# A change to a kernel

A Trainium2 kernel in raw Bass. Each change is traced through the code before it is run; then its result is given, and at the end why.

## The inputs

From the reference program:

~~~python
D_MODEL = 1024
BATCH = 1
SEQ = 256
DEPTH = 1
PLE_DIM = 256
EPS = 1e-6
GLA_HEADS = 4
GLA_DK = D_MODEL // 2 // GLA_HEADS
GLA_DV = D_MODEL // GLA_HEADS
GLA_RANK = 16
GLA_TAU = 16.0
GLA_CHUNK = 64
GLA_QK_W = GLA_HEADS * GLA_DK
GLA_V_W = GLA_HEADS * GLA_DV
ATT_GROUPS = ((128, 1), (512, 4), (2048, 16))
ATT_HEADS_PER_GROUP = 4
ATT_HEAD_DIM = 128
N_ATT_GROUPS = len(ATT_GROUPS)
N_ATT_HEADS = N_ATT_GROUPS * ATT_HEADS_PER_GROUP
ATT_W = ATT_HEADS_PER_GROUP * ATT_HEAD_DIM
ATT_BLOCK = 128
REL_BUCKETS = 32
REL_MAX_DIST = 2048
D_FF = 4 * D_MODEL
NEG_INF = -1e30
SPLIT_SIZES = (GLA_QK_W, GLA_QK_W, GLA_V_W, GLA_V_W, GLA_RANK,
               N_ATT_GROUPS * 3 * ATT_W, 2 * D_MODEL)
IN_COLS = sum(SPLIT_SIZES)
DEPTH_2 = 2
CHUNK = 64
N_MIXERS = 2
N_CONV_LAYERS = (DEPTH_2 + 1) // 2
N_MLA_LAYERS = DEPTH_2 // 2
D_FF_2 = 2816
FFN_RES_WEIGHT = 0.5
CONV_WIDTH = 31
N_HEADS = 8
QK_NOPE = 128
QK_ROPE = 64
V_HEAD = 128
Q_LORA = 512
KV_LORA = 256
Q_BLOCK = 128
def setup_inputs(seed=0):
    out = dict(first_inputs(seed))
    for name, value in second_inputs(seed + 1).items():
        if name != "x":
            out[name + "_2"] = value
    return out
def setup_inputs(seed=0):
    import zlib
    import numpy as np
    out = dict(_drawn_inputs(seed))
    spreads = {}
    factors = {'ln1': 3.483,
     'b_a': 3.555,
     'gla_gn': 7.559,
     'ln2': 3.054,
     'ln3': 54.508,
     'ffn_norm1_2': 5.117,
     'mix_norm_2': 4.343,
     'ffn_norm2_2': 5.973,
     'conv_norm_2': 4.15,
     'mla_q_norm_2': 8.0,
     'mla_kv_norm_2': 8.0,
     'final_norm_2': 8.084}
    for name, (base, spread) in spreads.items():
        noise = np.random.default_rng([zlib.crc32(name.encode()), seed]).standard_normal(out[name].shape)
        drawn = base * np.exp(spread * noise) if base else spread * noise
        out[name] = __import__('jax').numpy.asarray(drawn.astype(out[name].dtype))
    for name, factor in factors.items():
        out[name] = (out[name] * factor).astype(out[name].dtype)
    return out
~~~

## The kernel

This version passes the check below. Parts that the changes do not touch are left out, as marked.

~~~python
from contextlib import ExitStack
import numpy as np
import concourse.bass as bass
from concourse import mybir
F32 = mybir.dt.float32
F32R = mybir.dt.float32r
BF16 = mybir.dt.bfloat16
I32 = mybir.dt.int32
ACT = mybir.ActivationFunctionType
ALU = mybir.AluOpType
AX_X = mybir.AxisListType.X
P = 128
D = 1024
T = 256
NT = T // P
NC = D // P
EPS = 1e-6
W = 256
RING = 8
# ... lines 20 to 48 left out
COPIES_ACT, COPIES_DVE, COPIES_POOL = COPIES[0:5], COPIES[5:12], COPIES[12:16]
SILENT = ("conv", "ffn1_up0", )
ATT_AT = {2: (64, 68, 72), 0: (32, 36, 44), 1: (40, 48, 56)}
GLA_AT = {("gla_k", 1): "z", ("gla_v", 0): "log", ("gla_v", 1): "cum", ("gla_v", 2): "q'", ("gla_v", 3): "kdec",
          ("att_q2", 0): "scores", ("att_q2", 1): "upd0", ("att_k2", 0): "upd2", ("att_k2", 1): "o",
# ... lines 54 to 59 stand in the diff
def bias_table():
    out = np.zeros((REL_BUCKETS + 1, ATT_G, BIAS_N), np.float32)
    exact = REL_BUCKETS // 2
    for g, (win, dil) in enumerate(ATT_GROUPS):
        for j in range(BIAS_N):
# ... lines 65 to 84 left out
def lin(const, coeff, i):
    return const if i is None or coeff == 0 else i * coeff + const
class Phase:
    def __init__(self, name, src, groups, kns, moving, evac, layout="F", width=W, loop=None):
        self.name, self.src, self.groups, self.kns = name, src, groups, kns
        self.moving, self.evac, self.layout, self.width, self.loop = moving, evac, layout, width, loop
        self.k0 = [sum(kns[:j]) for j in range(len(kns))]
    def segments(self):
        if self.loop is None:
            yield list(range(self.groups)), None
# ... lines 95 to 98 left out
        yield list(range(first + per * turns, self.groups)), None
    def halves(self, g):
        return self.name in WIDE and (g < self.groups - 1 or self.evac[0] in ("keep", "keep_tok"))
    def block(self, g, j):
        return self.block0 + g * len(self.kns) + j
def program(nc, a, out):
    with ExitStack() as ctx:
        def sb(name, shape, dt=F32):
            return ctx.enter_context(nc.sbuf_tensor(name, shape, dt))
        def sem(name):
            return ctx.enter_context(nc.semaphore(name))
# ... lines 110 to 113 left out
        raw_guard = nc.sbuf_tensor("raw", [P, RING, 4, 2, W], F32)
        raw = raw_guard.__enter__()
        raw_guard.__exit__(None, None, None)
        wsplit = sb("wsplit", [P, RING, 4, 2, W], F32R)
# ... lines 118 to 134 left out
        rstd_tok = sb("rstd_tok", [P, NT])
# ... lines 136 to 162 left out
        ps = ctx.enter_context(nc.psum_tensor("ps", [P, 2, 2, 512], F32))
# ... lines 164 to 167 left out
        def unit(u):
            return units(u)[:, 0, :]
# ... lines 170 to 176 left out
        def cols(ap, at=0, width=W):
# ... lines 178 to 197 left out
        phases = []
# ... lines 199 to 221 left out
        for kind, g in (("pg", 0), ("pg", 1), ("pp", 0), ("pp", 1), ("pg", 2), ("pp", 2), ("pg", 3), ("pp", 3)):
            if kind == "pg":
                add(f"w_pg{g}", cols(a["w_pg"][0], g * W), 1, K8, from_xa, ("func", ACT.Sigmoid, 2 * g))
            else:
                add(f"w_pp{g}", cols(a["w_pp"][0], g * W), 1, [2], from_parts(16), ("ple", g))
        def ffn(w, i, nxt):
            add(f"{w}_up{i}", pair_cols(a[f"{w}_w1_2"][i], a[f"{w}_w3_2"][i]), 2 * FF2 // W, K8,
                from_parts(22) if (w, i) == ("ffn1", 0) else from_xa, ("swiglu",), loop=(2, 4, 4))
            if nxt is None:
# ... lines 231 to 249 left out
        add("ukv_nope", lora(ukv, 0, NOPE, NOPE + VH, 2), 4, [2], from_parts(8), ("keep", 32))
        add("ukv_v", lora(ukv, NOPE, VH, NOPE + VH, 2), 4, [2], from_parts(8), ("keep_tok", 40), layout="T")
        add("w_o", cols(a["mla_w_o_2"][0]), 4, K8, from_parts(0), ("resid", 1.0, gn["ffn_norm2_2"] + 8))
        ffn("ffn2", 1, None)
        by = {p.name: p for p in phases}
        blocks, nblk, ngrp, ngate, nkept, nlow = [], 0, 0, 0, 0, 0
        GATES = {"func": 1, "swiglu": 0.5, "glu": 0.5}
        for p in phases:
# ... lines 258 to 263 stand in the diff
            blocks += [(p, g, j) for g in range(p.groups) for j in range(len(p.kns))]
        moving, made = {}, 0
        for name, n in (("w_in", 8), ("ogla", 8), ("oatt", 4), ("mix", 8), ("mlp1", 8), ("mlp2", 32), ("w_pg", 8),
                        ("ple", 2), ("ffn1_up0", 8), ("ffn1_down0", 22), ("pw1", 8), ("conv", 8), ("ffn2_up0", 8),
                        ("ffn2_down0", 22), ("ffn1_up1", 8), ("ffn1_down1", 22), ("mla_a", 8), ("cq", 4),
# ... lines 269 to 271 left out
        source = {**{f"y_gla{g}": "ogla" for g in range(4)}, **{f"y_att{g}": "oatt" for g in range(4)}, "w_out": "mix", **{f"w_pp{g}": "ple" for g in range(4)}, **{f"w_pg{g}": "w_pg" for g in range(4)}, "pw2": "conv", "mla_kr": "mla_a",
                  "uq_nope": "cq", "uq_rope": "cq", "ukv_nope": "ckv", "ukv_v": "ckv", "w_o": "omla"}
        for p in phases:
            p.ready = moving[source.get(p.name, p.name if p.name in moving else "w_in")]
        after = {"w_out": "mlp1", "mlp2": "w_pg", "pw2": "ffn2_up0", "ffn1_down0": "pw1", "ffn2_down0": "ffn1_up1",
                 "ffn1_down1": "mla_a", "w_o": "ffn2_up1"}
# ... lines 278 to 292 left out
        conv_last = ps[:, 1 - by["pw1"].group0 % 2, 0, 0:T]
        def conv_out(i, c):
            return conv_last if (i, c) == (3, 1) else misc[:, i, c * T:(c + 1) * T]
        conv_ss = ps[:, by["pw1"].group0 % 2, 0, T:T + NT]
        conv_r = ps[:, 1 - by["pw1"].group0 % 2, 0, T:2 * T]
# ... lines 298 to 308 left out
        turned_q = [unit(48 + h) for h in range(MLA_H)]
        turned_k = [unit(56), unit(57)]
        MARK_ROWS = ((P // 2, 3 * P // 4), (0, P // 4))
        x_tok = flat(44, 8).rearrange("p (t n) -> p t n", t=NT)
        out_tok = flat(52, 8).rearrange("p (t n) -> p t n", t=NT)
        gain_row = flat(60, 4)
        xrow = flat(0, 8).rearrange("p (t n) -> p t n", t=NT)
# ... lines 316 to 347 left out
        copied_dve = sem("copied_dve")
        copied_pool = sem("copied_pool")
        conv_w_ready = sem("conv_w_ready")
        half_squared = sem("half_squared")
        conv_w_dve = sem("conv_w_dve")
# ... lines 353 to 358 stand in the diff
        ready = sem("ready")
        gate_in = sem("gate_in")
        gate_out = sem("gate_out")
        new_x = sem("new_x")
        squared = sem("squared")
        summed = sem("summed")
        norm_sum = sem("norm_sum")
# ... lines 366 to 372 stand in the diff
        turned = sem("turned")
        x_high = sem("x_high")
        x_copied = sem("x_copied")
        s_ha = sem("s_ha")
        s_ln1 = sem("s_ln1")
# ... lines 378 to 390 left out
        name_steps("pe", ["ln1T"] + [f"xT{c}" for c in range(4)]
                   + ["rstd", "gainT", "ha", "rel", "z", "cum", "scores", "koutT", "upd0", "upd1", "upd2", "o", "oT", "att0.qk0", "att0.qk"]
                   + [n for h in range(3) for n in (f"att{h}.pT", f"att{h}.pv", f"att{h + 1}.qk0", f"att{h + 1}.qk")]
                   + ["att3.pT", "att3.pv", "pT", "tapsT", "conv0", "conv1", "conv2", "conv3a", "conv3", "convr", "rope_k", "rope_q0", "rope_q1", "ckv.tokT"]
                   + heads(("qk", 0), ("pT", 2), ("pv", 3)) + ["ffn2_up1.tokT", "xtok0", "xtok1"])
        name_steps("dv", ["ln1", "ss", "diag", "ha_w", "gain", "ha", "rel", "z", "abs", "log", "b", "blast", "gla_in", "attn"]
# ... lines 397 to 399 left out
                   + ["rope_k", "rope_q0", "rope_q1"]
# ... lines 401 to 407 left out
        def dv_did(e, n):
            e.wait_ge(s_dv, order["dv"][n])
        def ac_did(e, n):
            e.wait_ge(s_ac, order["ac"][n])
        def locate(s):
            return blocks[s]
        block = ctx.enter_context(nc.Block())
        @block.sync
        def _(sp):
            for half, landed_x in ((0, s_x), (1, s_x2)):
                at = slice(half * D // 2, (half + 1) * D // 2)
                sp.dma_start(flat(0, 8).rearrange("p (t n) -> p t n", t=NT)[:, :, at],
                             a["x"][0].rearrange("(t p) n -> p t n", p=P)[:, :, at]).then_inc(landed_x, 16)
            def load(p, g, j, s0, i, per):
                if p.name == "w_o" and g == 3 and j == 0:
                    sp.wait_ge(used, by["uq_nope"].block0)
                    sp.dma_start(gain_row, a["final_norm_2"].partition_broadcast(P)).then_inc(s_gain_row, 16)
                if s0 >= RING:
                    sp.wait_ge(used, lin(s0 - RING + 1, RING, i))
                kn = p.kns[j]
                if p.evac[0] in ("swiglu", "glu"):
                    where = (lin(g // 2, per // 2, i), g % 2)
                else:
                    where = lin(g, per, i)
                pieces = p.src(where, p.k0[j], kn)
                for c, n, src in pieces:
                    sp.dma_start(raw[:, s0 % RING, 0:kn, 1, c:c + n], src).then_inc(raw_landed[s0 % RING], 16)
            for p in phases:
                for groups, turns in p.segments():
                    if turns is None:
                        for g in groups:
                            for j in range(len(p.kns)):
                                load(p, g, j, p.block(g, j), None, 0)
                    else:
                        with sp.Fori(0, turns) as i:
                            for g in groups:
                                for j in range(len(p.kns)):
                                    load(p, g, j, p.block(g, j), i, len(groups))
# ... lines 446 to 450 left out
        landed, tally = [], [0] * RING
        for s, (p, g, j) in enumerate(blocks):
            tally[s % RING] += 16 * len(p.src((0, 0) if p.evac[0] in ("swiglu", "glu") else 0, 0, 1))
            landed.append(tally[s % RING])
        @block.tensor
        def _(pe):
            mm = nc.tensor.matmul
            def product_group(p, g, i, per, first, part=None):
                bank = (p.group0 + g) % 2
                if p.group0 + g >= 2 and (part is None or 0 in part):
                    pe.wait_ge(val_done, lin(p.group0 + g - 1, per, i))
                nk = sum(p.kns)
                for j in range(len(p.kns)) if part is None else part:
                    kn = p.kns[j]
                    s = p.block(g, j)
                    slot = s % RING
                    F = p.layout == "F"
                    def operands(kk, c):
                        mov, w = p.moving(p.k0[j] + kk), wsplit[:, slot, kk, :, :]
# ... lines 470 to 473 left out
                    def high(kk, c, end):
                        mov, w, wh, _, mh, _ = operands(kk, c)
                        still, both = (wh, mov) if F else (mh, w)
                        return mm(ps[:, bank, c, :], still, both.rearrange("p h t -> p (h t)"),
                                  start=p.k0[j] + kk == 0, stop=end, skip_group_check=True)
                    def low(kk, c, end):
                        _, _, wh, wl, mh, ml = operands(kk, c)
                        still, moves = (wl, mh) if F else (ml, wh)
                        return mm(ps[:, bank, c, T:2 * T], still, moves, start=False, stop=end, skip_group_check=True)
# ... lines 483 to 488 stand in the diff
                    if rows and j % 2 == 0:
# ... lines 490 to 512 stand in the diff
                            st, en = k == 0, k == nk - 1
                            if p.halves(g):
                                high(kk, c, False)
                                last = low(kk, c, en)
# ... lines 517 to 519 left out
                            for n, (still, moves) in enumerate(terms):
                                last = mm(ps[:, bank, c, 0:T], still, moves, start=st and n == 0, stop=en and n == 2,
                                          skip_group_check=True)
                    last.then_inc(used, 1)
# ... lines 524 to 527 left out
            def conv_sum(early):
                q = pairs["conv"][0]
                if early:
                    pe.wait_ge(val_done, by["pw1"].group0 + 7)
                    pe.wait_ge(summed, q + 3)
                for c in range(1 if early else 2):
# ... lines 534 to 538 left out
                    for t in range(NT):
# ... lines 540 to 543 left out
            def idle_products(n):
                for _ in range(n):
                    mm(ps[:, by["pw1"].group0 % 2, 1, 0:T], ones[:, :], cos[:, :], start=True, stop=True,
                       skip_group_check=True)
            def conv_factors():
                dv_did(pe, "convdiag")
                for t in range(NT):
# ... lines 551 to 563 left out
            for _ in range(5):
                transpose_to(ps[:, 1, 1, 0:P], ident[:, :])
            pe.wait_ge(s_ln1, 16)
            transpose_to(ps[:, 0, 0, 0:NC], gain_rows[0:NC, :], NC).then_inc(s_pe, 1)
# ... lines 568 to 674 left out
            def attend(name, step, ng, qk, value, masked=False, par=0):
# ... lines 676 to 700 left out
                if step == "pv":
                    ac_did(pe, f"{name}.pT")
                    o = misc[:, 3, 0:T] if ng > 1 else ps[:, 1 - by["w_o"].group0 % 2, par % 2, 0:T]
# ... lines 704 to 706 left out
                    for g in range(ng):
                        for t in range(NT):
# ... lines 709 to 712 left out
            def att_head(h, step):
                if step == "qk":
                    if h == 0:
                        pe.wait_ge(kept, by["att_v1"].kept0 + 2)
                        dv_did(pe, "og")
                if step == "pv" and h:
                    dv_did(pe, f"att{h - 1}.o")
                attend(f"att{h}", step, ATT_G, lambda g: [(unit(ATT_AT[g][0] + h), unit(ATT_AT[g][1] + h))],
                       lambda g, t: unit(ATT_AT[g][2] + 2 * (h // 2) + t)[:, (h % 2) * P:(h % 2) * P + P])
# ... lines 722 to 736 left out
            def key_turn():
                pe.wait_ge(kept, by["mla_kr"].kept0 + 1)
                mm(misc[:, 2, 0:T], ropec[:, 1:1 + P], plain[:, 6, :], start=True, stop=True).then_inc(s_pe, 1)
            def query_turns():
                pe.wait_ge(kept, by["uq_rope"].kept0 + 2)
# ... lines 742 to 746 left out
            def mla_head(h, step):
                if step == "qk" and h in (0, 4):
                    pe.wait_ge(turned, 2 + h // 4)
                if step == "qk" and h >= 2:
# ... lines 751 to 757 stand in the diff
                       lambda g: [(plain[:, 20 + h, :], plain[:, 32 + h, :]),
                                  (turned_q[h], turned_k[h % 2])],
                       lambda g, t: plain[:, 40 + 2 * (h // 2) + t, (h % 2) * P:(h % 2) * P + P],
                       masked=True, par=h)
# ... lines 762 to 767 left out
            for p in phases:
                for groups, turns in p.segments():
                    if turns is not None:
                        with pe.Fori(0, turns) as i:
                            for g in groups:
                                product_group(p, g, i, len(groups), False)
                        continue
                    for g in groups:
                        if p.name == "ukv_v" and g < 3:
# ... lines 777 to 803 left out
                        if p.name == "mlp2" and g == 0:
                            pe.wait_ge(s_p, 16)
                            for k in range(2):
                                for t in range(NT):
                                    last = transpose_to(misc[:, 0, k * T + t * P:k * T + (t + 1) * P],
                                                        unit(64 + t)[:, k * P:(k + 1) * P])
# ... lines 810 to 837 left out
        def _(act):
            act_fn = nc.scalar.activation
# ... lines 840 to 845 left out
            def load_table(func):
                act_fn(idle[0:1, :], ident[0:1, 0:1], func)
# ... lines 848 to 850 left out
            def round_block(p, g, j, s0, i):
                slot, kn = s0 % RING, p.kns[j]
                act.wait_ge(raw_landed[slot], lin(landed[s0], 16, i))
                nc.scalar.copy(wsplit[:, slot, 0:kn, 0, 0:p.width], raw[:, slot, 0:kn, 1, 0:p.width]
                               ).then_inc(hi_done, 1)
# ... lines 856 to 871 left out
            def take_lohalf(p, g, i, per):
                G = p.group0 + g
                act.wait_ge(used, lin(p.block(g, len(p.kns) - 1) + 1, RING if i is not None else 0, i))
                if G >= 2:
                    act.wait_ge(val_done, lin(G - 1, per, i))
                nc.scalar.copy(lohalf[:, G % 2, :, :], ps[:, G % 2, :, T:2 * T]).then_inc(lohalf_done, 1)
            def square_pair(name, c, src):
# ... lines 879 to 885 left out
                if name == "ln_f":
                    for k in range(2):
                        last = act_fn(sq[:, q % 2, k, :], src[:, k, :], ACT.Square,
                                      scale=gain_sq[:, 2 * c + k:2 * c + k + 1])
                    last.then_inc(squared, 1)
                else:
                    act_fn(sq[:, q % 2, :, :], src, ACT.Square).then_inc(squared, 1)
            def norm_step(name, features=D):
# ... lines 894 to 897 left out
                last = act_fn(root[:, :], conv_ss if name == "conv" else misc[:, 3, 0:T], ACT.Sqrt, bias=consts[:, 2:3] if name == "ln_f" else consts[:, 0:1], scale=1.0 / features)
                last.then_inc(norm_root, 1)
            def evacuate(p, g, i, per):
                kind = p.evac[0]
                if p.halves(g):
                    take_lohalf(p, g, i, per)
                if kind == "func":
                    n = p.gate0 + g
                    act.wait_ge(gate_in, n + 1)
                    act_fn(units(p.evac[2] + 2 * g, 2), t1[:, :, :], p.evac[1]).then_inc(gate_out, 1)
                if kind in ("swiglu", "glu") and g % 2 == 0:
                    n = p.gate0 + g // 2
                    act.wait_ge(gate_in, lin(n + 1, per // 2, i))
                    act_fn(gated[:, :, :], t1[:, :, :], ACT.Silu if kind == "swiglu" else ACT.Sigmoid
                           ).then_inc(gate_out, 1)
                if kind in ("resid", "ple"):
                    c = p.evac[1] if kind == "ple" else g
                    if kind == "ple":
                        act.wait_ge(new_x, new_x_at["ln_f"] + c + 1)
                        for k in (2 * c, 2 * c + 1):
                            last = act_fn(parts[:, 22 + k, 0, :], x[:, k, :], ACT.Copy, scale=gain_both[:, k:k + 1])
                        last.then_inc(ple_high, 1)
                    square_pair(pair_of[p.name], c, x[:, 2 * c:2 * c + 2, :])
                if kind == "out":
                    for t in range(NT):
                        act.wait_ge(new_tok, 2 * g + t + 1)
                        act_fn(sq[:, g % 2, t, :], x_tok[:, t, g * W:(g + 1) * W], ACT.Square,
# ... lines 925 to 941 stand in the diff
                    step(act_fn(flat(28, 4), flat(28, 4), ACT.Exp, scale=-1.0))
                    nc.scalar.activation(flat(28, 4), flat(28, 4), ACT.Ln, bias=1.0).then_inc(s_ac, 1)
                    settle()
                if k == "cum":
                    dv_did(act, "b")
                    act_fn(flat(40, 4), flat(36, 4), ACT.Exp)
                    act_fn(flat(44, 4), flat(36, 4), ACT.Exp, scale=-1.0).then_inc(s_ac, 1)
                    settle()
                    dv_did(act, "blast")
                    act_fn(blast[:, :], blast[:, :], ACT.Exp)
                    act_fn(flat(48, 4), flat(48, 4), ACT.Exp).then_inc(s_ac, 1)
                    settle()
                if k == "scores":
                    pe_did(act, "koutT")
                    dv_did(act, "gla_in")
                    nc.scalar.copy(flat(40, 4), misc_flat[:, 1024:2048]).then_inc(s_ac, 1)
                    settle()
                if k == "o":
                    pe_did(act, "o")
                    for n in range(8):
                        last = act_fn(unit(n), misc_flat[:, n * GLA_DV:(n + 1) * GLA_DV], ACT.Square,
# ... lines 963 to 965 left out
                    act_fn(stat[:, 8:16], stat[:, 0:8], ACT.Sqrt, bias=consts[:, 0:1], scale=1.0 / GLA_DV
                           ).then_inc(s_ac, 1)
                    settle()
            def attend(name, ng, what, par=0):
                l0, l1, p0, p1, st = softmax_places(ng, par)
                if what == "exp":
                    dv_did(act, f"{name}.max")
                    o0, o1 = logit_banks(ng, par) if ng == 1 else (l0, l1)
                    act_fn(l0, o0, ACT.Exp, bias=st[:, 2:3], accum_out=st[:, 4:5])
                    act_fn(l1, o1, ACT.Exp, bias=st[:, 3:4], accum_out=st[:, 5:6]).then_inc(s_ac, 1)
# ... lines 976 to 984 left out
            load_table(ACT.Sqrt)
            dv_did(act, "ln1")
            for c in range(4):
                if c >= 2:
                    round_block(*locate(c - 2), c - 2, None)
                pe_did(act, f"xT{c}")
                for k in (2 * c, 2 * c + 1):
                    last = act_fn(xa[:, k, 0, :], misc[:, c, (k % 2) * T:(k % 2 + 1) * T], ACT.Copy,
                                  scale=gain[:, k:k + 1])
                last.then_inc(x_high, 1)
            round_block(*locate(2), 2, None)
# ... lines 996 to 1001 left out
            round_block(*locate(3), 3, None)
            copy_input(1)
            dv_did(act, "ss")
            act_fn(root_tok[:, :], half_tok[:, :], ACT.Sqrt, bias=consts[:, 0:1], scale=1.0 / D).then_inc(s_ac, 1)
            settle()
            round_block(*locate(4), 4, None)
            copy_input(2)
            copy_input(3)
            def angles():
                dv_did(act, "trig")
                act_fn(sin[:, :], gained[:, 0, :], ACT.Sin, scale=0.5)
# ... lines 1013 to 1018 stand in the diff
                            for g in groups:
                                for j in range(len(p.kns)):
                                    ahead(p, g, j, i)
                                evacuate(p, g, i, len(groups))
                        continue
                    for g in groups:
                        for j in range(len(p.kns)):
# ... lines 1026 to 1034 left out
                        if p.name == "w_pg0":
                            dv_did(act, "lnf_gain")
                            act_fn(gain_sq[:, :], gain_sq[:, :], ACT.Sqrt, bias=consts[:, 0:1]).then_inc(s_ac, 1)
                            settle()
                            load_table(ACT.Sigmoid)
                        if p.name == "ffn1_up0" and g == 18:
                            norm_step("ffn1_up0")
                        if p.name == "gates" and g % 2 == 1:
                            attend(f"att{g // 2}", ATT_G, "exp")
                        if p.name == "pw1" and g in (2, 4, 6):
# ... lines 1045 to 1054 stand in the diff
                            angles()
                        if p.name == "mla_a" and g == 2:
                            norm_step("cq", Q_LORA)
                        if p.name == "ukv_v" and g < 3:
                            attend(f"mla{g}", 1, "exp", g)
# ... lines 1060 to 1064 left out
                if p.name == "pw1":
# ... lines 1066 to 1069 left out
                    load_table(ACT.Sqrt)
                    pe_did(act, "conv3a")
                    act_fn(sq[:, q % 2, 0, :], conv_out(3, 0), ACT.Square).then_inc(half_squared, 1)
                    pe_did(act, "conv3")
                    act_fn(sq[:, q % 2, 1, :], conv_out(3, 1), ACT.Square).then_inc(squared, 1)
                    act.wait_ge(norm_sum, norms["conv"] + 1)
                    act_fn(root_tok[:, :], conv_ss, ACT.Sqrt, bias=consts[:, 0:1], scale=1.0 / D).then_inc(norm_root, 1)
                    for i in range(4):
                        for c in (2 * i, 2 * i + 1):
                            dv_did(act, "convn0a" if c == 0 else f"convn{i}")
                            at = GAIN_AT["conv_norm_2"] + c
                            last = act_fn(plain[:, c, :], plain[:, c, :], ACT.Silu, scale=gain[:, at:at + 1])
# ... lines 1082 to 1089 left out
                if p.name == "ukv_v":
# ... lines 1091 to 1094 left out
            dv_did(act, "outsum")
            act_fn(root_tok[:, :], half_tok[:, :], ACT.Sqrt, bias=consts[:, 0:1], scale=1.0 / D).then_inc(s_ac, 1)
            dv_did(act, "out")
            for h in range(2):
                part = out_tok[:, 1, h * D // 2:(h + 1) * D // 2]
                act_fn(part, part, ACT.Copy, scale=rstd_tok[:, 1:2]).then_inc(scaled_act, 1)
                act.wait_ge(scaled_act, h + 1)
                act.dma_start(out[0][P:T, h * D // 2:(h + 1) * D // 2], part).then_inc(s_out, 16)
        @block.vector
        def _(v):
# ... lines 1105 to 1109 left out
            def step(ins):
                mine[0] += 1
                ins.then_inc(dve, 1)
                v.wait_ge(dve, lin(mine[0], loop[1], loop[0]))
# ... lines 1114 to 1116 left out
            def keep(p, g, ins):
                ins.then_inc(kept, 1)
                v.wait_ge(kept, p.kept0 + g + 1)
            def rest_block(p, g, j, s0, i):
                slot, kn = s0 % RING, p.kns[j]
                v.wait_ge(hi_done, lin(s0 + 1, RING, i))
                TT(wsplit[:, slot, 0:kn, 1, 0:p.width], raw[:, slot, 0:kn, 1, 0:p.width],
                   wsplit[:, slot, 0:kn, 0, 0:p.width].bitcast(F32), ALU.subtract).then_inc(lo_done, 1)
# ... lines 1125 to 1131 stand in the diff
                    rest_block(p, o // len(p.kns), o % len(p.kns), s, i)
            def split_gained(dst, src, at, n, gain=gain):
                for c in range(n):
                    ins = TS(dst[:, c, 0, :], src[:, c, :], gain[:, at + c:at + c + 1], None, ALU.mult)
                step(ins)
                for c in range(n):
                    STT(dst[:, c, 1, :], src[:, c, :], gain[:, at + c:at + c + 1], dst[:, c, 0, :].bitcast(F32),
                        ALU.mult, ALU.subtract).then_inc(ready, 1)
                halves[0] += n
            def after_split():
                if halves[0]:
                    v.wait_ge(ready, lin(halves[0], halves[1], loop[0]))
            def split(dst, src, n):
                step(vec.tensor_copy(dst[:, :, 0, :], src))
                TT(dst[:, :, 1, :], src, dst[:, :, 0, :].bitcast(F32), ALU.subtract).then_inc(ready, n)
# ... lines 1147 to 1151 left out
            def evacuate(p, g, i, per):
                kind, nch, G = p.evac[0], p.width // P, p.group0 + g
                r2 = bcast(rstd[:, :], nch)
                total = ps[:, G % 2, 0:nch, 0:T]
                def taken():
                    if not p.halves(g):
                        v.sem_inc(val_done, 1)
                if p.halves(g):
                    v.wait_ge(lohalf_done, lin(p.low0 + g + 1, per, i))
                    after_split()
                    TT(val[:, :, :], total, lohalf[:, G % 2, :, :], ALU.add).then_inc(val_done, 1)
                    v.wait_ge(val_done, lin(G + 1, per, i))
                    total = val[:, :, :]
                else:
                    v.wait_ge(used, lin(p.block(g, len(p.kns) - 1) + 1, RING if i is not None else 0, i))
                    after_split()
                if kind == "keep":
                    r = rstd2 if p.name in ("ukv_nope",) else rstd
                    scale = p.evac[2] if len(p.evac) > 2 else 1.0
                    keep(p, g, STT(units(p.evac[1] + 2 * g, nch), total, scale, bcast(r[:, :], nch),
# ... lines 1172 to 1194 left out
                if kind in ("swiglu", "glu") and g % 2 == 0:
                    n = p.gate0 + g // 2
                    v.wait_ge(gate_out, lin(n, per // 2, i))
                    TT(t1[:, :, :], total, r2, ALU.mult).then_inc(gate_in, 1)
                    v.wait_ge(gate_in, lin(n + 1, per // 2, i))
                    taken()
                if kind in ("swiglu", "glu") and g % 2 == 1:
# ... lines 1202 to 1205 left out
                    v.wait_ge(gate_out, lin(n + 1, per // 2, i))
# ... lines 1207 to 1231 left out
                if kind == "times":
                    v.wait_ge(gate_out, by["gates"].gate0 + 8)
# ... lines 1234 to 1259 left out
                if kind == "resid":
                    xs = x[:, 2 * g:2 * g + 2, :]
                    if p.name == "mlp2" or "_down" in p.name:
# ... lines 1263 to 1266 left out
                        STT(xs, val[:, :, :], p.evac[1], xs, ALU.mult, ALU.add).then_inc(new_x, 1)
                        v.wait_ge(new_x, new_x_at[pair_of[p.name]] + g + 1)
                    else:
                        STT(xs, total, p.evac[1], xs, ALU.mult, ALU.add).then_inc(new_x, 1)
# ... lines 1271 to 1276 left out
                if kind == "ple":
                    c = p.evac[1]
                    v.wait_ge(gate_out, by[f"w_pg{c}"].gate0 + 1)
# ... lines 1280 to 1286 left out
            def ple_rest(c):
                v.wait_ge(ple_high, c + 1)
                for k in (2 * c, 2 * c + 1):
                    STT(parts[:, 22 + k, 1, :], x[:, k, :], gain_both[:, k:k + 1], parts[:, 22 + k, 0, :].bitcast(F32),
                        ALU.mult, ALU.subtract).then_inc(ready, 1)
                halves[0] += 2
            def conv_weights(c):
                if c == 0:
                    v.wait_ge(const_ready, 1)
                    v.wait_ge(used, by["ffn1_down0"].block0)
# ... lines 1297 to 1328 left out
            def gla_step(k):
# ... lines 1330 to 1380 left out
                if k in ("og0", "og1"):
                    if k == "og0":
                        v.wait_ge(gate_out, by["hr"].gate0 + 4)
# ... lines 1384 to 1426 left out
            def rope_queries(n):
                pe_did(v, f"rope_q{n}")
                v.wait_ge(turned, n + 1)
# ... lines 1430 to 1442 left out
            def low_input(c):
                v.wait_ge(x_high, c + 1)
                after_split()
                for k in (2 * c, 2 * c + 1):
                    STT(xa[:, k, 1, :], misc[:, c, (k % 2) * T:(k % 2 + 1) * T], gain[:, k:k + 1],
                        xa[:, k, 0, :].bitcast(F32), ALU.mult, ALU.subtract).then_inc(ready, 1)
# ... lines 1449 to 1488 left out
            for p in phases:
                if p.name == "pw1":
                    v.wait_ge(used, p.block0)
                for groups, turns in p.segments():
                    if turns is not None:
# ... lines 1494 to 1496 left out
                        with v.Fori(0, turns) as i:
                            loop[:] = [i, per_turn]
                            for g in groups:
                                for j in range(len(p.kns)):
                                    ahead(p, g, j, i)
                                evacuate(p, g, i, len(groups))
# ... lines 1503 to 1508 left out
                    for g in groups:
# ... lines 1510 to 1512 left out
                        for j in range(len(p.kns)):
                            if p.name in ("w_pg1", "w_pg2", "w_pg3") and j == 1 or p.evac[0] == "ple":
                                evacuate(p, g, None, 0)
# ... lines 1516 to 1518 left out
                            if (p.name, g, j) in PLE_REST:
                                ple_rest(PLE_REST.index((p.name, g, j)))
                            if p.name == "ffn1_down0" and (g, j) in TABLES_AT:
                                conv_weights(TABLES_AT.index((g, j)))
# ... lines 1523 to 1543 left out
                            if g == 7:
                                split(parts[:, 18:22, :, :], units(20, 4), 4)
                            attend(f"att{g // 2}", ATT_G, "norm")
                        if p.name == "ukv_v":
                            if g < 3:
# ... lines 1549 to 1555 stand in the diff
                            done("ple_in", vec.tensor_copy(units(66, 2), misc[:, 0, :].rearrange(
                                "p (k t) -> p k t", k=2)))
                        if p.name == "uq_rope" and g == 1:
                            norm_step("ckv", rstd2)
                            rope_keys()
# ... lines 1561 to 1570 left out
                        if (p.name, g) in TOKENS:
                            pe_did(v, f"{TOKENS[p.name, g]}.tokT")
                            step(vec.reciprocal(rstd_tok[:, :], misc[:, 3, T:T + NT]))
# ... lines 1574 to 1586 left out
                if p.name == "pw1":
                    v.wait_ge(norm_root, norms["conv"] + 1)
                    vec.reciprocal(rstd_tok[:, :], root_tok[:, :]).then_inc(norm_read, 1)
                    v.wait_ge(norm_read, norms["conv"] + 1)
                    for t in range(NT):
                        ins = TS(conv_diag[:, t, :], ident[:, :], rstd_tok[:, t:t + 1], None, ALU.mult)
# ... lines 1593 to 1595 left out
                    def scaled(i):
                        if i in (0, 3):
                            for c in range(2):
                                ins = TT(unit(2 * i + c), conv_out(i, c), rstd[:, :], ALU.mult)
# ... lines 1600 to 1608 left out
                    def rest_pair(i):
                        ac_did(v, f"convh{i}")
                        TT(parts[:, 16 + 2 * i:18 + 2 * i, 1, :], units(2 * i, 2),
                           parts[:, 16 + 2 * i:18 + 2 * i, 0, :].bitcast(F32), ALU.subtract).then_inc(ready, 2)
# ... lines 1613 to 1637 left out
            for h in range(2):
                part = out_tok[:, 0, h * D // 2:(h + 1) * D // 2]
                TS(part, part, rstd_tok[:, 0:1], None, ALU.mult).then_inc(scaled_dve, 1)
        @block.gpsimd
        def _(pl):
            gp = nc.gpsimd
            mine = [0]
            def step(ins):
                mine[0] += 1
                ins.then_inc(pool, 1)
                pl.wait_ge(pool, mine[0])
            step(gp.memset(ident[:, :], 0.0))
            step(gp.affine_select(out=ident[:, :], in_=ident[:, :], compare_op=ALU.not_equal, fill=1.0, base=0,
                                  pattern=[[-1, P]], channel_multiplier=1))
            pl.sem_inc(ident_ready, 1)
            step(gp.memset(relrow[REL_BUCKETS:REL_BUCKETS + 1, :], 1.0))
            step(gp.memset(consts[:, 0:1], EPS))
            step(gp.memset(consts[:, 1:2], TWO_PI / 4))
            step(gp.memset(consts[:, 2:3], EPS * EPS))
            step(gp.memset(ha, 1.0))
            step(gp.memset(wa2, 0.0))
            step(gp.memset(w_ha, 0.0))
            step(gp.memset(tri[:, :], 1.0 / 16.0))
            step(gp.affine_select(out=tri[:, :], in_=tri[:, :], compare_op=ALU.is_ge, fill=0.0, base=0,
                                  pattern=[[1, P]], channel_multiplier=-1))
            step(gp.memset(tri[0:GLA_CHUNK, GLA_CHUNK:P], 0.0))
            step(gp.memset(quad[:, :], 0.0))
            for q in range(4):
                step(gp.affine_select(out=quad[:, :], in_=quad[:, :], compare_op=ALU.not_equal, fill=1.0,
                                      base=-32 * q, pattern=[[-1, 32]], channel_multiplier=1))
            gp.memset(ones[:, :], 1.0).then_inc(const_ready, 1)
            def shift_copies(n):
                dv_did(pl, f"glu{n}")
                if n >= 2:
                    pe_did(pl, f"conv{n - 2}")
                for h, q in COPIES_POOL:
                    last = gp.tensor_copy(*shift_copy(n, h, q))
                last.then_inc(copied_pool, 1)
                pl.wait_ge(copied_pool, n + 1)
            def conv_weights(c):
                gp.tensor_tensor(conv_w(c), quad[:, :].unsqueeze(1).unsqueeze(1).to_broadcast([P, 8, 4, 32]),
                                 conv_taps(c), ALU.mult).then_inc(conv_w_ready, 1)
            def small_inputs():
                pl.wait_ge(used, 1)
                pl.dma_start(w_ha[:, :, 0:GLA_RANK], rows(w_in)[:, :, COL_HA:COL_HA + GLA_RANK]).then_inc(s_ha, 16)
                dv_did(pl, "ss")
                at = 0
                for name, n in GAINS:
                    v = a[name]
                    v = v if len(v.shape) == 1 else v.rearrange("a n -> (a n)")
                    if at:
                        pl.dma_start(gain_rows[at:at + n, :], v.rearrange("(c p) -> c p", p=P)).then_inc(s_rows, 16)
                    at += n
                for q in range(3):
                    pl.dma_start(wa2[32 * q:32 * q + GLA_RANK, :], a["w_a2"][0]).then_inc(s_setup, 16)
                pl.dma_start(wa2[96:97, :], a["b_a"]).then_inc(s_setup, 16)
                pl.dma_start(relrow[0:REL_BUCKETS, :], a["rel_bias"]).then_inc(s_setup, 16)
                pl.dma_start(onehot, a["bias_c"].rearrange("b g j -> b (g j)")).then_inc(s_setup, 16)
# ... lines 1696 to 1707 stand in the diff
                    for odd in range(2):
                        half = slice(odd * ROPE, (odd + 1) * ROPE)
# ... lines 1710 to 1715 stand in the diff
                    pl.dma_start(bias_dram.rearrange("g h j -> h g j"), relout.rearrange("h (g j) -> h g j", g=ATT_G)
                                 ).then_inc(s_rel, 16)
                    pl.wait_ge(s_rel, 16)
                    pe_did(pl, "z")
                    for h in range(ATT_H):
                        if h >= 2:
                            dv_did(pl, f"att{h - 2}.max")
                        src = bass.AP(bias_dram.tensor, h * BIAS_N,
                                      [[1, P], [ATT_H * BIAS_N, ATT_G], [1, T]])
                        pl.dma_start(sbias[:, h % 2, :, :], src).then_inc(s_bias[h % 2], 16)
                if name == "w_pg":
                    pe_did(pl, "att3.pv")
                    pl.dma_start(units(64, 2), a["p"][0, 0].rearrange("(t p) n -> p t n", p=P)).then_inc(s_p, 16)
                    step(gp.memset(dw_rows, 0.0))
                    dw = a["conv_w_dw_2"][0].rearrange("j (h g c) -> h g j c", h=2, c=32)
                    for h in range(2):
                        for m in range(8):
                            nt = min(4, CONV_W - 4 * m)
                            pl.dma_start(dw_rows[16 * m:16 * m + 16, h * P:h * P + 32 * nt].rearrange(
                                "g (j c) -> g j c", j=nt), dw[h, :, 4 * m:4 * m + nt, :]).then_inc(s_dw, 16)
                if name == "conv":
                    dv_did(pl, "taps")
                    pl.wait_ge(used, by["pw1"].block0)
                    for i in range(2):
                        gp.memset(shifted(i)[:, :, :, 0:CONV_W - 1], 0.0)
                        last = gp.memset(shifted(i)[:, :, :, SHIFTED - 3:SHIFTED], 0.0)
                    last.then_inc(pads_zero, 1)
                    pl.wait_ge(pads_zero, 1)
# ... lines 1744 to 1746 left out
                    pl.wait_ge(conv_w_ready, NC - 5)
                    shift_copies(1)
                if norms[name]:
                    pl.wait_ge(norm_sum, norms[name])
                if name == "mla_a":
                    step(gp.memset(units(48, MLA_H + 2), 0.0))
                    for odd, marks in enumerate(MARK_ROWS):
                        for t, r in enumerate(marks):
                            step(gp.memset(plain[r:r + 1, 48 + odd:48 + MLA_H:2, t * P:t * P + MLA_CHUNK], 1.0))
                            step(gp.memset(plain[r:r + 1, 56 + odd, t * P + MLA_CHUNK:(t + 1) * P], NEG))
# ... lines 1757 to 1760 left out
                for c in range(n):
                    q = q0 + c
                    pl.wait_ge(squared, q + 1)
                    if name == "conv" and c == 3:
                        pl.wait_ge(norm_sum, norms[name] + 1)
                        pl.sem_inc(summed, 1)
# ... lines 1767 to 1769 left out
                    else:
                        pl.wait_ge(summed, q)
                        step(gp.tensor_tensor(acc[:, 1, :], sq[:, q % 2, 0, :], sq[:, q % 2, 1, :], ALU.add))
                        gp.tensor_tensor(acc[:, 0, :], acc[:, 0, :], acc[:, 1, :], ALU.add).then_inc(summed, 1)
                    if name == "conv" and c < 2:
                        pl.wait_ge(summed, q + 1)
# ... lines 1776 to 1804 left out
~~~

## The check

Each version is built for the chip and then run in the instruction-level simulator with its race detector on. The run must end, and the outputs must be finite and agree with the reference within bounds. A version can fail by a data race, a semaphore race, a deadlock, NaN or inf, wrong values, a read of memory that it has not written, or a refusal by the build. The simulator fills memory that was never written with NaN and refuses most reads of bytes that still belong to an earlier tile.

## Change 1, to the kernel above

~~~diff
--- before.py
+++ after.py
@@ -54,6 +54,7 @@
           ("att_v2", 0): "on0", ("hr", 0): "on1", ("hr", 1): "oT", ("att_q0", 0): "og0", ("att_q0", 1): "og1"}
 WIDE = (["gla_q", "gla_k", "gla_v", "hr", "w_out", "mlp1", "mlp2", "pw2", "w_o"] + [f"att_{w}{g}" for w in "qkv" for g in range(3)]
         + [f"ffn{n}_{w}{i}" for n in (1, 2) for w in ("up", "down") for i in range(2)])
+POOL_REST = ("ukv_nope", "ukv_v")
 TOKENS = {("uq_nope", 1): "ckv", ("ffn2_up1", 1): "ffn2_up1"}
 TABLES_AT = [(0, 2), (0, 4), (0, 6), (1, 3), (1, 5)]
 PLE_REST = [("w_pp1", 0, 0), ("w_pg2", 0, 0), ("w_pg3", 0, 0)]
@@ -258,6 +259,7 @@
             p.block0, p.group0, p.gate0, p.kept0, p.low0 = nblk, ngrp, ngate, nkept, nlow
             nlow += sum(p.halves(g) for g in range(p.groups))
             nkept += p.groups if p.evac[0] in ("keep", "keep_tok") else 0
+            p.by_pool = sum(q.groups * len(q.kns) for q in phases[:phases.index(p)] if q.name in POOL_REST)
             nblk += p.groups * len(p.kns)
             ngrp += p.groups
             ngate += int(p.groups * GATES.get(p.evac[0], 0))
@@ -353,6 +355,7 @@
         raw_landed = [sem(f"raw_landed{i}") for i in range(RING)]
         hi_done = sem("hi_done")
         lo_done = sem("lo_done")
+        lo_pool = sem("lo_pool")
         used = sem("used")
         lohalf_done = sem("lohalf_done")
         val_done = sem("val_done")
@@ -366,7 +369,6 @@
         norm_root = sem("norm_root")
         norm_read = sem("norm_read")
         kept = sem("kept")
-        values_kept = sem("values_kept")
         const_ready = sem("const_ready")
         ple_high = sem("ple_high")
         ident_ready = sem("ident_ready")
@@ -483,6 +485,11 @@
                     places = [(kk, c) for kk in range(kn) for c in range(p.width // P)]
                     ends = j == len(p.kns) - 1
                     rows = p.halves(g) and not (first and (ends or p.name == "pw2"))
+                    def low_there():
+                        if p.name in POOL_REST:
+                            pe.wait_ge(lo_pool, p.by_pool + g + 1)
+                        else:
+                            pe.wait_ge(lo_done, lin(s - p.by_pool + 1, RING if i is not None else 0, i))
                     def input_there(kk, c):
                         if first and c == 0:
                             pe.wait_ge(ready, p.ready + p.k0[j] + kk + 1)
@@ -490,23 +497,23 @@
                         if F:
                             pe.wait_ge(hi_done, lin(s + 1, RING if i is not None else 0, i))
                         else:
-                            pe.wait_ge(lo_done, lin(s + 1, RING if i is not None else 0, i))
+                            low_there()
                         for kk, c in places:
                             input_there(kk, c)
                             high(kk, c, False)
                         if F:
-                            pe.wait_ge(lo_done, lin(s + 1, RING if i is not None else 0, i))
+                            low_there()
                         for kk, c in places:
                             last = low(kk, c, ends and kk == kn - 1)
                     elif rows:
-                        pe.wait_ge(lo_done, lin(s + 1, RING if i is not None else 0, i))
+                        low_there()
                         for kk, c in places:
                             input_there(kk, c)
                             low(kk, c, False)
                         for kk, c in places:
                             last = high(kk, c, ends and kk == kn - 1)
                     else:
-                        pe.wait_ge(lo_done, lin(s + 1, RING if i is not None else 0, i))
+                        low_there()
                         for kk, c in places:
                             k = p.k0[j] + kk
                             input_there(kk, c)
@@ -751,7 +758,7 @@
                     ac_did(pe, f"mla{h - 2}.exp")
                 if step == "pv":
                     if h < 2:
-                        pe.wait_ge(values_kept, 4)
+                        pe.wait_ge(kept, by["ukv_v"].kept0 + 4)
                     else:
                         pe.wait_ge(ready, by["w_o"].ready + h - 1)
                 attend(f"mla{h}", step, 1,
@@ -925,17 +932,6 @@
                                accum_out=sum_tok[:, t, g:g + 1]).then_inc(squared_tok, 1)
                 if kind == "keep_sq":
                     square_pair("cq" if g < 2 else "ckv", g % 2, units(2 * g, 2))
-            def keep_values(p, g):
-                G = p.group0 + g
-                act.wait_ge(used, p.block(g, len(p.kns) - 1) + 1)
-                dv_did(act, "rope_q1")
-                for t in range(NT):
-                    last = act_fn(unit(p.evac[1] + 2 * g + t), ps[:, G % 2, t, 0:T], ACT.Copy,
-                                  scale=rstd_tok[:, t:t + 1])
-                last.then_inc(values_kept, 1)
-                act.wait_ge(values_kept, g + 1)
-                act.wait_ge(val_done, G)
-                act.sem_inc(val_done, 1)
             def gla_step(k):
                 if k == "z":
                     dv_did(act, "abs")
@@ -1013,6 +1009,8 @@
                 act_fn(cos[:, :], gained[:, 1, :], ACT.Sin, scale=-0.5, bias=consts[:, 1:2]).then_inc(s_ac, 1)
                 settle()
             for p in phases:
+                if p.name == "ukv_nope":
+                    load_table(ACT.Exp)
                 for groups, turns in p.segments():
                     if turns is not None:
                         with act.Fori(0, turns) as i:
@@ -1045,10 +1043,7 @@
                             shift_copies(g // 2 - 1)
                         if p.evac[0] == "out" and g == 3:
                             load_table(ACT.Sqrt)
-                        if p.name == "ukv_v":
-                            keep_values(p, g)
-                        else:
-                            evacuate(p, g, None, 0)
+                        evacuate(p, g, None, 0)
                         if (p.name, g) in GLA_AT:
                             gla_step(GLA_AT[p.name, g])
                         if p.name == "att_v2" and g == 0:
@@ -1125,7 +1120,7 @@
             def ahead(p, g, j, i):
                 s = p.block(g, j) + REST_AHEAD
                 if i is None:
-                    if s < len(blocks):
+                    if s < len(blocks) and locate(s)[0].name not in POOL_REST:
                         rest_block(*locate(s), s, None)
                 else:
                     o = g * len(p.kns) + j + REST_AHEAD
@@ -1549,7 +1544,7 @@
                                 attend(f"mla{g}", 1, "max", par=g)
                             if 1 <= g < 3:
                                 attend(f"mla{g - 1}", 1, "norm", par=g - 1)
-                        if p.name not in ("w_pg1", "w_pg2", "w_pg3", "ukv_v") and p.evac[0] != "ple":
+                        if p.name not in ("w_pg1", "w_pg2", "w_pg3") and p.evac[0] != "ple":
                             evacuate(p, g, None, 0)
                         if p.name == "mlp2" and g == 0:
                             pe_did(v, "pT")
@@ -1696,12 +1691,21 @@
                 pl.dma_start(ropec[:, :], a["rope_c"]).then_inc(s_setup, 16)
                 pl.dma_start(posi, a["positions_2"][0].partition_broadcast(P)).then_inc(s_setup, 16)
             small_inputs()
+            def pool_rest(p, g):
+                slot, kn = p.block(g, 0) % RING, p.kns[0]
+                pl.wait_ge(hi_done, p.block(g, 0) + 1)
+                gp.tensor_tensor(wsplit[:, slot, 0:kn, 1, :], raw[:, slot, 0:kn, 1, :],
+                                 wsplit[:, slot, 0:kn, 0, :].bitcast(F32), ALU.subtract).then_inc(lo_pool, 1)
+                pl.wait_ge(lo_pool, p.by_pool + g + 1)
             def turn_adds():
                 dv_did(pl, "rope_k")
                 for odd in range(2):
                     half = slice(odd * ROPE, (odd + 1) * ROPE)
                     last = gp.tensor_tensor(turned_k[odd][half, :], plain[half, 6, :], t1[half, 0, :], ALU.add)
                 last.then_inc(turned, 1)
+                pl.wait_ge(turned, 1)
+                for g in range(4):
+                    pool_rest(by["ukv_nope"], g)
                 for n in range(2):
                     dv_did(pl, f"rope_q{n}")
                     q = units(28 + 2 * n, 2)
@@ -1710,6 +1714,9 @@
                         first = 48 + 4 * n + odd
                         last = gp.tensor_tensor(plain[half, first:first + 3:2, :], q[half, :, :], t1[half, :, :], ALU.add)
                     last.then_inc(turned, 1)
+                    pl.wait_ge(turned, n + 2)
+                    for g in (0,) if n == 0 else (1, 2, 3):
+                        pool_rest(by["ukv_v"], g)
             for name, (q0, n) in pairs.items():
                 if name == "mlp1":
                     dv_did(pl, "rel")
~~~

### Trace

1. Hunks in order.
- `POOL_REST = ("ukv_nope", "ukv_v")`: new constant.
- `p.by_pool`: number of Pool-handled blocks in earlier phases.
- New semaphore `lo_pool`; `values_kept` removed.
- PE `low_there()` replaces four `lo_done` waits; waits on `lo_pool` or on `lo_done` shifted by `by_pool`.
- PE `mla_head` "pv", h<2: waits `kept >= ukv_v.kept0 + 4`.
- ACT `keep_values` removed (it read `ps`, `rstd_tok`, wrote `unit(40+2g+t)`, incremented `values_kept`, `val_done`).
- ACT `load_table(ACT.Exp)` before `ukv_nope`, writes `idle`.
- ACT calls `evacuate` for `ukv_v`.
- DVE `ahead` skips `rest_block` for the eight Pool blocks.
- DVE calls `evacuate` for `ukv_v` (`kept`, `val_done`).
- Pool `pool_rest`: reads `raw`, `wsplit` high, writes `wsplit` low; called in `turn_adds`, with new self-waits on `turned`.

2. Counts of `lo_pool`. Both phases have 4 groups with `kns=[2]`, one block per group. Let B = `ukv_nope.block0`; `ukv_nope` holds B..B+3, `ukv_v` B+4..B+7, `w_o` starts at B+8. `by_pool` is 0, 4, and 8 for `w_o` and `ffn2_*1`. Pool order: nope 0..3 gives 1..4, v0 gives 5, v1..3 give 6..8. PE waits `by_pool + g + 1`: 1..4, then 5..8. Each increment is followed by `pl.wait_ge(lo_pool, ...)`, so one increment alone meets each value. The counts agree.

3. Counts of `lo_done`. DVE increments for blocks 0..B-1 (value B), skips eight, and block B+8 gives B+1. PE at s=B+8 waits `s - 8 + 1` = B+1. In the `ffn2_up1` loop each turn adds RING=8 on both sides, and the loop branch of `ahead` never reaches a Pool block, since those lie in unlooped phases after `uq_rope`. Before `ukv_nope` `by_pool` is 0 and the value is unchanged. Other users of `lo_done` are not among the printed lines.

4. Data ordering of `pool_rest`. It waits `hi_done >= block+1`; `round_block` increments that after `act.wait_ge(raw_landed[slot], ...)` and its copy, so both `raw` and the high half are written. Does the slot's old low half still have a PE reader? The load waited `used >= s0 - RING + 1`, incremented by the last matmul of block s-8, and the chain runs on through `raw_landed` and `hi_done`. Does the next DMA into the slot overwrite `raw[..., 1, :]` while Pool reads it? It waits `used >= s+1`, which PE gives only after `low_there()`. Width is W=256 for both phases, so `:` matches `0:p.width`. This holds line by line.

5. Legality. All operands are SBUF, so the ban on GpSimd touching PSUM is not met. The output is a float32r view of `wsplit`, inputs F32. Whether a Pool `tensor_tensor` may write float32r, the Trainium skill does not say; its cast rule for float32r concerns DMAs. No printed Pool line is known to write such a view (the type of `turned_k` and `plain` is left out). A refusal stays possible, unshown.

6. Deadlock around the nope blocks. Pool reaches `pool_rest(ukv_nope, 0)` after `dv_did(pl, "rope_k")`. DVE does `rope_keys()` at `uq_rope` g=1, before `ukv_nope`; PE's `key_turn` needs `kept >= mla_kr.kept0 + 1`. In the `pe` step list "rope_k" precedes "rope_q0", and `query_turns` needs only `uq_rope.kept0 + 2`. Pool then waits `hi_done` B+1..B+4 before the adds of `rope_q0`. ACT rounds ahead of the group it stands at (the prologue rounds blocks 0..4, so about five ahead), so B+3 is rounded around `uq_nope`, needing only `used >= B-4` for the load. Nothing there waits on `turned`.

7. Deadlock around the value blocks. `rope_queries(n)` waits `pe_did rope_q{n}` and `turned >= n+1`. n=0: `turned` 1 comes before any `pool_rest`. Pool then adds, `turned`=2, waits `hi_done >= B+5`, whose load needs `used >= B-3`, a `uq` block. n=1: DVE needs `turned >= 2`, already given before that wait. Pool gives `turned`=3, then v1..3 need `hi_done` B+6..B+8, loads needing `used >= B-2..B`. PE's v0 therefore needs DVE "rope_q0", and v1 needs "rope_q1". The removed `keep_values` had `dv_did(act, "rope_q1")` at g=0, so "rope_q1" never depended on evacuating `ukv_v` g=0; the `dv` step list has the rope steps before the heads. PE's qk of head 0 waits `turned >= 2`, met without v blocks. If ACT rounds B+7 near `ukv_nope` g=2, it precedes `attend("mla0", "exp")`. Where `rope_queries` is called is left out. No printed cycle.

8. `val_done`. Before, ACT gave one increment per `ukv_v` group. Now ACT's `evacuate` for kind "keep_tok": `halves` is false (`ukv_v` is not in `WIDE`), and no printed branch matches, so ACT does nothing. DVE's `evacuate` waits `used >= block+1` and reads `ps[:, G % 2, 0:2, 0:T]`. The "keep_tok" branch is left out; `halves` and `nkept` name the kind, and `att_head` waits `att_v1.kept0 + 2`, consistent with DVE keeping such groups through `keep` and `taken()`. One increment per group then keeps PE's `val_done >= group0 + g - 1` true.

9. `kept`. `nkept` already counted the four `ukv_v` groups. `ukv_v.kept0 = ukv_nope.kept0 + 4`; `keep` increments and waits `kept0 + g + 1`, reaching `kept0 + 4` at g=3. Can PE's pv of head 0 stand before product group 3? The old wait for `values_kept` 4 required group 3 in the same place. Does DVE block before evacuating g=3 on something after pv0? At g=1,2 it does "norm" of heads 0,1 and "max" of heads ≤2; "norm" follows exp, and the PE order has qk at offset 0, pT at 2, pv at 3. Evacuation of g waits only on `used`. No later phase uses "keep", so no later count moves.

10. Does the new DVE write to `unit(40+2g+t)` or read of `rstd_tok` lose an order? The removed waits were `used`, "rope_q1", `values_kept`, `val_done`. `rstd_tok` is written on DVE by `step(vec.reciprocal(rstd_tok...))` at (`uq_nope`, 1), self-waited, so the read is ordered. "rope_q1" is DVE's own step. Pool's adds read units 28..31 and `t1`, and write 48..55; 40..47 is untouched by them. If the branch uses `t1`, Pool's read after "rope_q1" could collide; that branch is not printed.

11. PSUM. DVE now reads banks of `ps[:, G % 2]` that ACT read. PE writes the other parity, guarded by `val_done`. The mla output `ps[:, 1 - w_o.group0 % 2, par % 2, 0:T]` has the parity of `ukv_v` g=3 (G = `w_o.group0` - 1). pv for h<2 waits `kept0 + 4`, incremented by the instruction reading group 3; if the branch issues one read per t, completion of the last covers the strict FIFO queue. That wait closes the bank reuse.

12. `load_table(ACT.Exp)` writes `idle[0:1]`, as the earlier `load_table(ACT.Sigmoid)` did many self-waits before; it reads `ident`, long set. Its neighbours are `norm_step` and `round_block`, on other bytes. A write-after-write on `idle` without a nearer ACT self-wait is remote.

13. Weighing. Counts of `lo_pool`, `lo_done`, `kept` and `val_done` agree, and no printed cycle forms. The riskiest new access is Pool's write of the low half of `wsplit`, closed by `pl.wait_ge(hi_done, p.block(g, 0) + 1)` before and `pe.wait_ge(lo_pool, p.by_pool + g + 1)` after. Residual risks: refusal of a float32r output on Pool, a deadlock through unprinted call sites, a race in the unprinted branch. The forecast is a pass.

Verdict before the run: it passes the check (chance of passing: 66 in 100).

### Result

The version passed the check. It also gave the right result on a Trainium2 chip.

## Why change 1 passed

A near version failed with a data race:

~~~text
RaceCondition: Serialization hazard (Pool instruction with Q7 core 0 reading SBUF partitions 64-79 then Pool instruction with Q7 core 4 reading SBUF partitions 64-79): the earlier instruction is Pool instruction #105 and engine Pool is only synchronized with Pool instructions through #103 when the current instruction issues; two Q7 cores both reading, or both writing, the same 16 SBUF partitions at the same time can corrupt data and hang the Pool engine (seen on trn2 hardware). Make the Pool engine wait for the earlier instruction's completion before it issues the current one.
Earlier instruction:
[cut]
~~~

From that version to this one:

~~~diff
--- before.py
+++ after.py
@@ -1697,4 +1697,5 @@
                 gp.tensor_tensor(wsplit[:, slot, 0:kn, 1, :], raw[:, slot, 0:kn, 1, :],
                                  wsplit[:, slot, 0:kn, 0, :].bitcast(F32), ALU.subtract).then_inc(lo_pool, 1)
+                pl.wait_ge(lo_pool, p.by_pool + g + 1)
             def turn_adds():
                 dv_did(pl, "rope_k")
@@ -1703,4 +1704,5 @@
                     last = gp.tensor_tensor(turned_k[odd][half, :], plain[half, 6, :], t1[half, 0, :], ALU.add)
                 last.then_inc(turned, 1)
+                pl.wait_ge(turned, 1)
                 for g in range(4):
                     pool_rest(by["ukv_nope"], g)
@@ -1713,4 +1715,5 @@
                         last = gp.tensor_tensor(plain[half, first:first + 3:2, :], q[half, :, :], t1[half, :, :], ALU.add)
                     last.then_inc(turned, 1)
+                    pl.wait_ge(turned, n + 2)
                     for g in (0,) if n == 0 else (1, 2, 3):
                         pool_rest(by["ukv_v"], g)
~~~

The weak place is the Pool queue. `pool_rest` covers all 128 partitions and now stands beside the adds of `turn_adds`, which cover only `half`. For `odd` = 1 that is partitions 64 to 127, if `ROPE` equals `QK_ROPE` = 64.

The rule comes from the message: two Q7 cores must not both read, or both write, the same 16 partitions at once, whatever the bytes. On trn2 this has been seen to corrupt data and hang the engine, as the message says; the near version was not run on a chip. The message does not name the pair in the part printed. Likely #105 is an `odd` = 1 add, where core 0 reads 64-79, and the later instruction is the next `pool_rest`, where core 4 reads them. Its `hi_done` wait does not imply that the add has completed. `pl.wait_ge(turned, 1)` and `pl.wait_ge(turned, n + 2)` close add then subtract. `pl.wait_ge(lo_pool, p.by_pool + g + 1)` closes subtract then add. Removing one wait alone: not run.

Before the change each pair of query adds followed `dv_did(pl, f"rope_q{n}")`, and `rope_queries` likely gives that step only after `v.wait_ge(turned, n + 1)`.

The Trainium skill's "GPSIMD Engine Reference" agrees that consecutive Pool instructions are no barrier between cores.

The trace in hindsight. No conclusion of a numbered step is false, but two sentences are inexact. Step 9 says that evacuation waits only on `used`, yet the printed `after_split()` also waits on `ready`, and step 10 leaves out the key adds, which read unit 6 and write units 56 and 57. The trace still missed the nearest risk. Step 1 listed the self-waits on `turned` and never tested them. Step 2 read the `lo_pool` self-wait only as a counting matter. Step 13 ranked the `hi_done` and `lo_pool` ordering as riskiest, not the Q7 core overlap.

Steps 2 to 4 carried the forecast, and their counts hold: `by_pool` 0, 4, 8; `lo_pool` 1 to 8; `lo_done` B+1 at block B+8.

Steps 6 and 7 rested on unprinted call sites and a guessed rounding lead; steps 8, 10 and 11 on the unprinted "keep_tok" branch. The result settles these doubts: the build accepts the float32r output on Pool, and the run shows no deadlock and no race over `t1` or `idle`.

To carry over. When a change places a 128-partition Pool instruction next to a Pool instruction on a partition range that starts above 0, check that Pool waits on the earlier one's completion semaphore in both orders, even where the two share no bytes.
